# A change to a kernel

A Trainium2 kernel in raw Bass. Each change is traced through the code before it is run; then its result is given, and at the end why.

## The inputs

From the reference program:

~~~python
D_MODEL = 1024
BATCH = 1
SEQ = 256
DEPTH = 2
RET_HEADS = 8
RET_DK = 64
RET_DV = D_MODEL // RET_HEADS
RET_CHUNK = 128
RET_ROPE_BASE = 10000.0
ATT_HD = 64
ATT_HEADS = D_MODEL // ATT_HD
ATT_KV_HEADS = 4
WINDOW = 128
ATT_BLOCK = 128
ROPE_DIMS = ATT_HD // 4
ROPE_THETA = 500000.0
PEER_HEADS = 8
PEER_NKEYS = 128
PEER_EXPERTS = PEER_NKEYS * PEER_NKEYS
PEER_QDIM = 256
PEER_TOPK = 16
PEER_CHUNK = 128
EPS = 1e-6
NEG_INF = -1e30
kernel_name = "hybrid_retention_swa_peer_adaln"
_drawn_inputs = setup_inputs
def setup_inputs(seed: int = 0) -> dict:
    key = jax.random.key(seed)
    ks = jax.random.split(key, 18)
    D = D_MODEL
    in_w = 2 * RET_HEADS * RET_DK + 2 * RET_HEADS * RET_DV + ATT_HEADS * ATT_HD + 2 * ATT_KV_HEADS * ATT_HD + 2 * D
    nrm = jax.random.normal
    x = nrm(ks[0], (BATCH, SEQ, D), jnp.float32)
    c = nrm(ks[1], (BATCH, D), jnp.float32)
    positions = (jnp.arange(SEQ, dtype=jnp.int32)[None, :]
                 + jax.random.randint(ks[2], (BATCH, 1), 0, 1024, dtype=jnp.int32))
    ada_w = nrm(ks[3], (DEPTH, D, 6 * D), jnp.float32) * (0.2 * D ** -0.5)
    ada_b = nrm(ks[4], (DEPTH, 6 * D), jnp.float32) * 0.1
    norm1_g = 1.0 + 0.05 * nrm(ks[5], (DEPTH, D), jnp.float32)
    norm2_g = 1.0 + 0.05 * nrm(ks[6], (DEPTH, D), jnp.float32)
    w_in = nrm(ks[7], (DEPTH, D, in_w), jnp.float32) * D ** -0.5
    ret_gn_g = 1.0 + 0.05 * nrm(ks[8], (DEPTH, RET_HEADS * RET_DV), jnp.float32)
    sinks = 0.5 * nrm(ks[9], (DEPTH, ATT_HEADS), jnp.float32)
    w_out = nrm(ks[10], (DEPTH, D, D), jnp.float32) * D ** -0.5
    peer_wq = nrm(ks[11], (DEPTH, D, PEER_HEADS * PEER_QDIM), jnp.float32) * D ** -0.5
    peer_k1 = nrm(ks[12], (DEPTH, PEER_HEADS, PEER_NKEYS, PEER_QDIM // 2), jnp.float32) * (PEER_QDIM // 2) ** -0.5
    peer_k2 = nrm(ks[13], (DEPTH, PEER_HEADS, PEER_NKEYS, PEER_QDIM // 2), jnp.float32) * (PEER_QDIM // 2) ** -0.5
    peer_u = nrm(ks[14], (DEPTH, PEER_EXPERTS, D), jnp.float32) * D ** -0.5
    peer_v = nrm(ks[15], (DEPTH, PEER_EXPERTS, D), jnp.float32) * PEER_HEADS ** -0.5
    final_g = 1.0 + 0.05 * nrm(ks[16], (D,), jnp.float32)
    return {"x": x, "c": c, "positions": positions, "ada_w": ada_w, "ada_b": ada_b,
            "norm1_g": norm1_g, "norm2_g": norm2_g, "w_in": w_in, "ret_gn_g": ret_gn_g,
            "sinks": sinks, "w_out": w_out, "peer_wq": peer_wq, "peer_k1": peer_k1,
            "peer_k2": peer_k2, "peer_u": peer_u, "peer_v": peer_v, "final_g": final_g}
def setup_inputs(seed=0):
    import zlib
    import numpy as np
    out = dict(_drawn_inputs(seed))
    spreads = {}
    factors = {'norm1_g': 5.647, 'norm2_g': 5.557, 'ret_gn_g': 8.0, 'sinks': 32.762}
    for name, (base, spread) in spreads.items():
        noise = np.random.default_rng([zlib.crc32(name.encode()), seed]).standard_normal(out[name].shape)
        drawn = base * np.exp(spread * noise) if base else spread * noise
        out[name] = __import__('jax').numpy.asarray(drawn.astype(out[name].dtype))
    for name, factor in factors.items():
        out[name] = (out[name] * factor).astype(out[name].dtype)
    return out
~~~

## The kernel

This version passes the check below. Parts that the changes do not touch are left out, as marked.

~~~python
from contextlib import ExitStack
import concourse.bass as bass
import concourse.mybir as mybir
import numpy as np
F32 = mybir.dt.float32
F32R = mybir.dt.float32r
F16 = mybir.dt.float16
I32 = mybir.dt.int32
U32 = mybir.dt.uint32
ALU = mybir.AluOpType
ACT = mybir.ActivationFunctionType
AX_X = mybir.AxisListType.X
ds = bass.ds
P = 128
D = 1024
SEQ = 256
DEPTH = 2
EPS = 1e-6
KC = D // P
TB = SEQ // P
RH, RDK, RDV = 8, 64, 128
# ... lines 22 to 25 left out
PH, NKEYS, TOPK = 8, 128, 16
UNITS = TB * PH
# ... lines 28 to 30 left out
N_WIN = 52
N_ROT = 9
GA_RAW = 41
N_WOUT, N_WQ, N_U, N_V = KC, 2 * PH, NKEYS, NKEYS
# ... lines 35 to 37 left out
B_U = B_WQ + N_WQ
B_V = B_U + N_U
N_TOKEN = C_AQ - C_RV + C_GB - C_AV
E_WIN = N_WIN - N_TOKEN
E_WQ, E_U, E_ALL = E_WIN, E_WIN + N_WQ, E_WIN + N_WQ + N_U
N_BLOCKS = B_V + N_V
RING = 4
LONG = 16
N_MOD = 6 * KC
SH1, SC1, G1, SH2, SC2, G2 = range(0, N_MOD, KC)
MOD_FIRST = 2 * KC
MOD_GROUP = 4
MOD_V = G2
# ... lines 51 to 57 left out
N_GATE = SEQ // BATCH
POOL_TOK, ACT_TOK = 3, 4
GATE_SCALE = 1024.0
N_SPARSE = 32
SPARSE_LAYERS = (1,)
N_PICK = PH * TOPK
SP_GROUPS = P // N_SPARSE
SP_STEPS = N_PICK // SP_GROUPS
SP_SLOTS = 4
# ... lines 67 to 74 stand in the diff
W_PT0 = W_DS
W_HF = W_DS + RH * DW
W_SQ = W_HF + KC * SEQ
W_JUNK = W_SQ
W_ROT = W_SQ + 1024
W_DECAY = W_SQ + KC * SEQ
W_S0 = W_DECAY
W_PT1 = W_DECAY
W_TRIG = W_DECAY + RH * DW
# ... lines 84 to 86 left out
W_S1 = W_VTOK + TB * VW
# ... lines 88 to 99 left out
N_PROD = N_U - M_PROD
# ... lines 101 to 111 left out
    return PH * half + 2 * pair + one, 2 * pair + half
def sparse(l):
    return l in SPARSE_LAYERS
def dense_tokens(l):
    return SEQ - N_SPARSE if sparse(l) else SEQ
def n_gate(l):
    return dense_tokens(l) // BATCH
def gates_before(l):
    return sum(n_gate(a) for a in range(l))
# ... lines 121 to 129 stand in the diff
K_ALL = K_SEL + N_SPARSE
V_N1, V_N2, V_GN, V_FIN = 0, 16, 32, 48
V_ADAB = 56
V_SINK = V_ADAB + DEPTH * N_MOD
V_C = V_SINK + DEPTH * AH
V_ALL = V_C + KC
TWO_PI_1 = 6.28125
TWO_PI_2 = float(np.float32(2 * np.pi - 6.28125))
TWO_PI_3 = float(np.float32(2 * np.pi - 6.28125 - np.float64(np.float32(2 * np.pi - 6.28125))))
# ... lines 139 to 144 left out
class Steps:
    def __init__(self, eng, sem):
        self.eng, self.sem, self.n, self.shift = eng, sem, 0, 0
# ... lines 148 to 151 left out
    def wait(self, value=None):
        self.eng.wait_ge(self.sem, self.n + self.shift if value is None else value)
    def link(self, ins):
        self.done(ins)
        self.wait()
    def loop(self, count, per, body, first=0):
        start = self.n
        with self.eng.Fori(first, count) as i:
            self.shift = (i - first) * per if per else 0
            body(i)
            assert self.n - start == per, (self.n - start, per)
        self.n, self.shift = start + (count - first) * per, 0
def build(nc, x, c, positions, consts, decay, mask, vectors, ada, win, wout, wq, keys, u, v, u_rows, out):
    ctx = ExitStack()
    with ctx:
        def sb(name, shape, dt=F32):
            return ctx.enter_context(nc.sbuf_tensor(name, shape, dt))
        def sem(name):
            return ctx.enter_context(nc.semaphore(name))
        big = sb("big", [P, NKEYS * SEQ])
        xT = sb("xT", [P, KC, SEQ])
        h_both = sb("h_both", [P, 2, KC, SEQ], F32R)
        h_hi, h_lo = h_both[:, 0], h_both[:, 1]
# ... lines 175 to 182 stand in the diff
        mod_ring1 = hot2[:].rearrange("p s b n -> p s (b n)")
        con = sb("con", [P, K_ALL])
        vec = sb("vec", [P, V_ALL])
        mod = sb("mod", [P, DEPTH, N_MOD])
        alpha = sb("alpha", [P, KC])
        rt = sb("rt", [P, 3, SEQ])
        mod_sum = sb("mod_sum", [P, 2 * MOD_GROUP])
        small = sb("small", [P, 2, 4, AH])
        moment = sb("moment", [P, 4, TB * RH])
        acted = sb("acted", [P, 2, SEQ])
        iota16 = sb("iota16", [P, NKEYS], F16)
        row16 = sb("row16", [P, SEQ], F16)
        neg = sb("neg", [P, N_GATE, ACT_TOK])
        cond_t = sb("cond_t", [P, KC])
        spare = sb("spare", [P, 2 * N_PICK + 3 * SP_STEPS])
        ident_r = sb("ident_r", [P, P], F32R)
        ps = ctx.enter_context(nc.psum_tensor("ps", [P, 8, 512], F32))
# ... lines 200 to 202 left out
        sel = con[:, K_SEL:K_SEL + N_SPARSE]
        picked = spare[:, 0:2 * N_PICK].rearrange("p (a k) -> p a k", a=2)
        spread = spare[:, 2 * N_PICK:2 * N_PICK + 2 * SP_STEPS].rearrange("p (a k) -> p a k", a=2)
        dots = spare[:, 2 * N_PICK + 2 * SP_STEPS:]
        h_tok = cond
        def words(at, *shape):
            n = int(np.prod(shape))
            ap = big[:, at:at + n]
# ... lines 211 to 220 left out
        vtok = words(W_VTOK, TB, VW)
# ... lines 222 to 225 left out
        ro_tok = words(W_HF, TB * RH, RDV)
# ... lines 227 to 240 left out
        mixed = words(0, D)
# ... lines 242 to 250 left out
        hi_ready, lo_ready, block_done, out_taken = map(sem, ("hi_ready", "lo_ready", "block_done", "out_taken"))
        small_in, vec_in, x_in, c_in, pos_in = map(sem, ("small_in", "vec_in", "x_in", "c_in", "pos_in"))
        act_step, vec_step, unit_step = map(sem, ("act_step", "vec_step", "unit_step"))
        sig_c, cond_ready, angles, trig_made, trig_out, trig_in = map(sem, (
# ... lines 255 to 262 left out
        x_ready, sq_ready, ssq_ready, root_ready, scaled_x, hhi_ready, h_ready = map(sem, (
            "x_ready", "sq_ready", "ssq_ready", "root_ready", "scaled_x", "hhi_ready", "h_ready"))
        wide_copied = sem("wide_copied")
        swap_in = [sem(f"swap_in{s}") for s in range(2)]
        sin_done, rotated, v_copied = map(sem, ("sin_done", "rotated", "v_copied"))
        ret_scored, ret_decayed, ret_out, ret_copied = map(sem, ("ret_scored", "ret_decayed", "ret_out", "ret_copied"))
        gn_shift = sem("gn_shift")
        gn_mean, gn_sq, gn_std, gn_normed, gn_turned, gn_scaled, gates_in = map(sem, (
            "gn_mean", "gn_sq", "gn_std", "gn_normed", "gn_turned", "gn_scaled", "gates_in"))
        att_taken, mix_done = map(sem, ("att_taken", "mix_done"))
        att_scored, att_max, att_exp, att_prob, att_turned, att_copied, att_out = map(sem, (
            "att_scored", "att_max", "att_exp", "att_prob", "att_turned", "att_copied", "att_out"))
        att_masked = sem("att_masked")
        merged, mhi_ready, mlo_ready = map(sem, ("merged", "mhi_ready", "mlo_ready"))
        score_ready, score_copied = map(sem, ("score_ready", "score_copied"))
        shifted, exped, gates_ready, choice_turned, choices_ready = map(sem, (
            "shifted", "exped", "gates_ready", "choice_turned", "choices_ready"))
        hot1_ready, hot2_pool, hot2_act, hot2_dve, gate_mat, gate_used = map(sem, (
# ... lines 281 to 287 stand in the diff
        tok_spread = sem("tok_spread")
        row_in = [sem(f"row_in{a}") for a in range(SP_SLOTS)]
        result, stored = map(sem, ("result", "stored"))
# ... lines 291 to 296 stand in the diff
            def load(src, i, j, base, l):
                n = base + RING * i + j
                ge(sp, lo_ready, n - RING + 1)
                sp.dma_start(raw[:, j, :], src(l, RING * i + j)).then_inc(raw_in[j], 16)
            ada_all = ada.rearrange("l n p d -> (l n) p d")
            def mod_load(n, s, used):
                ge(sp, mod_used, used)
                sp.dma_start(mod_ring1[:, s, :], ada_all[n]).then_inc(mod_in1[s], 16)
            def swap(l, g):
                c, half = (2 * g, RDK // 2) if g < 4 else (C_AQ + 2 * (g - 4), AHD // 8)
                ge(sp, rotated, N_ROT * l + g - 1)
                sp.wait_ge(out_taken, l * EV + evicted(c + 1) + 1)
                for at in (0, half, RDK, RDK + half):
                    to = at + half if at % RDK == 0 else at - half
                    sp.dma_start(rot_tmp[to:to + half, g % 2], pj[at:at + half, c:c + 2, :]).then_inc(swap_in[g % 2], 16)
            def mods_first(g, which):
                for a in range(2):
                    n = (SH1, SC1)[which] + 2 * g + a
                    s = MOD_GROUP * g + 2 * which + a
                    by_pe = which and g >= PE_GROUP
# ... lines 317 to 322 left out
            sp.dma_start(xT[:], x).then_inc(x_in, 16)
            for which in range(2):
                mods_first(0, which)
            mods_first(2, 1)
            for which in range(2):
                mods_first(1, which)
# ... lines 329 to 338 left out
            srcs = [(N_WIN, lambda l, m: win[l, m]), (N_WOUT, lambda l, m: wout[l, m]),
                    (N_WQ, lambda l, m: wq[l, m]), (N_U, lambda l, m: u[l, m]), (N_V, lambda l, m: v[l, m])]
            for l in range(DEPTH):
                base = l * N_BLOCKS
                for q, (count, src) in enumerate(srcs):
                    first = 0
# ... lines 345 to 348 left out
                    if q == 0:
                        if l:
                            for j in range(RING):
                                load(src, 0, j, base, l)
                            sp.wait_ge(block_done, l * N_BLOCKS)
# ... lines 354 to 366 left out
                        first = N_WIN // RING
                    if q == 1:
# ... lines 369 to 371 left out
                        first = N_WOUT // RING
                    if q == 4 and l + 1 < DEPTH:
# ... lines 374 to 386 left out
                        first = n_both
                    if q == 3 and sparse(l):
# ... lines 389 to 392 left out
                        for g in range(SP_GROUPS - 1):
                            sp.dma_start(h_tok[N_SPARSE * g:N_SPARSE * (g + 1), :], h_tok[P - N_SPARSE:P, :]).then_inc(tok_spread, 16)
# ... lines 395 to 398 left out
                        for g in range(SP_GROUPS):
                            sp.dma_start(spread[N_SPARSE * g:N_SPARSE * (g + 1)],
                                         picked[P - N_SPARSE:P, :, SP_STEPS * g:SP_STEPS * (g + 1)]).then_inc(picks_spread, 16)
                        first = SPREAD_AT
# ... lines 403 to 406 left out
                    if q == 1:
                        sp.wait_ge(att_out, TB * (l + 1))
# ... lines 409 to 442 left out
        def _(act):
            st = Steps(act, act_step)
            def round_hi(n, j):
                act.wait_ge(raw_in[j], (n - j) * (16 // RING) + 16)
                ge(act, block_done, n - 1)
                nc.scalar.copy(w_hi[:, j % 2, :], raw[:, j, :]).then_inc(hi_ready, 1)
            def take(n, dst, func, j):
                act.wait_ge(block_done, n + 1)
                nc.scalar.activation(dst, bank(E[j % 2])[:, 0:SEQ], func).then_inc(out_taken, 1)
# ... lines 452 to 458 left out
            def squares(q):
                if q == 0:
                    root_table()
                for k in range(KC):
# ... lines 463 to 465 left out
                    else:
                        act.wait_ge(x_ready, KC * (q - 1) + k + 1)
                    nc.scalar.activation(sq[:, k, :], xT[:, k, :], ACT.Square).then_inc(sq_ready, 1)
# ... lines 469 to 485 left out
            for l in range(DEPTH):
                norm(2 * l, SH1, l * N_BLOCKS)
                def copy_v(f):
                    act.wait_ge(block_done, l * N_BLOCKS + C_RV + 4 * (f + 1))
                    for t in range(TB):
                        nc.scalar.copy(vtok[:, t, V_HALF * f:V_HALF * (f + 1)], bank((E, M)[f][t])).then_inc(v_copied, 1)
                def copy_av():
                    act.wait_ge(block_done, l * N_BLOCKS + C_GB)
                    nc.scalar.copy(vtok[:, :, D:VW], bank(M[1]).rearrange("p (t n) -> p t n", t=TB)).then_inc(v_copied, 1)
# ... lines 495 to 500 left out
                def square(g):
                    act.wait_ge(gn_mean, 4 * l + g + 1)
                    for i in range(4 * g, 4 * g + 4):
                        nc.scalar.activation(junk, ro_tok[:, i, :], ACT.Square, bias=moment[:, 1, i:i + 1],
                                             accum_out=moment[:, 2, i:i + 1]).then_inc(gn_sq, 1)
                        act.wait_ge(gn_sq, TB * RH * l + i + 1)
# ... lines 507 to 522 left out
                def exps(b, g):
                    w = P * (b + 1)
                    sm = small[:, b]
                    if g == 0:
                        act.wait_ge(att_max, TB * l + b + 1)
# ... lines 528 to 545 left out
                for m in range(N_WIN):
# ... lines 547 to 549 left out
                    if wide(l, m):
                        act.wait_ge(block_done, n + 1)
                        nc.scalar.copy(pj[:, m:m + 1, :], bank(E[m % 2])[:, SEQ:2 * SEQ]).then_inc(wide_copied, 1)
                    elif not (C_RV <= m < C_AQ or C_AV <= m < C_GB):
                        if wide(l, m - 1):
                            act.wait_ge(out_taken, l * EV + evicted(m))
# ... lines 556 to 587 left out
                    if m in (41, 42):
                        gb = pj[:, C_GB + 4 * (m - 41):C_GB + 4 * (m - 40), :]
                        act.wait_ge(out_taken, l * EV + evicted(GA_RAW))
# ... lines 591 to 596 left out
                act.wait_ge(block_done, l * N_BLOCKS + N_WIN)
# ... lines 598 to 606 left out
                def copy_scores(pair):
                    for g in (2 * pair, 2 * pair + 1):
                        act.wait_ge(score_ready, 8 * l + g + 1)
                        unit = PH * (g % 2) + 2 * pair
                        nc.scalar.copy(score[:, unit:unit + 2, :],
                                       bank(M[g % 2]).rearrange("p (a n) -> p a n", a=2)).then_inc(score_copied, 1)
# ... lines 613 to 622 left out
                def hot(b):
# ... lines 624 to 630 left out
                    st.wait()
# ... lines 632 to 640 left out
                nd = dense_tokens(l)
# ... lines 642 to 645 left out
                for m in range(N_U):
# ... lines 647 to 657 left out
                    act.wait_ge(block_done, n + 1)
# ... lines 659 to 664 left out
                    nc.scalar.activation(o, bank(E[m % 2])[:, 0:nd], ACT.Gelu).then_inc(out_taken, 1)
                    if m == 2:
                        copy_scores(3)
                    if sparse(l) and m in (TOK_AT + 2, TOK_AT + 3):
# ... lines 669 to 672 left out
                        nc.scalar.copy(h_tok[P - N_SPARSE:P, 512 * half:512 * (half + 1)], bank(M[half])[P - N_SPARSE:P]).then_inc(tok_copied, 1)
# ... lines 674 to 682 left out
                def outputs(i, end=False):
                    for j in range(RING):
                        m = RING * i + j
                        n = l * N_BLOCKS + B_V + m
                        if not (end and j >= 2):
                            act.wait_ge(block_done, n + 1)
                            round_p(m + 2, j % 2)
                        if not (end and (j == 3 or j == 2 and l == DEPTH - 1)):
                            round_hi(n + 2, (j + 2) % RING)
                act.wait_ge(producted, (l + 1) * N_PROD)
                if sparse(l):
                    st.loop(SP_ACT_AT // RING, 0, outputs)
                    act.wait_ge(row_used, SP_STEPS)
# ... lines 696 to 701 left out
                for g in range(0 if sparse(l) else 4):
                    if g < 3:
                        act.wait_ge(y_done, 3 * l + g + 1)
                    else:
                        act.wait_ge(block_done, (l + 1) * N_BLOCKS)
                    nc.scalar.activation(words(W_PJ, 4, 512)[:, g, :], bank(Y[2 * (g % 2) + g // 2]), ACT.Copy,
                                         scale=1.0 / GATE_SCALE).then_inc(y_copied, 1)
# ... lines 709 to 711 left out
        def _(dve):
            st = Steps(dve, vec_step)
            us = Steps(dve, unit_step)
            tt, ts, stt = nc.vector.tensor_tensor, nc.vector.tensor_scalar, nc.vector.scalar_tensor_tensor
            def low(n, j):
                dve.wait_ge(hi_ready, n + 1)
                tt(w_lo[:, j % 2, :], raw[:, j, :], w_hi[:, j % 2, :].bitcast(F32), ALU.subtract).then_inc(lo_ready, 1)
# ... lines 719 to 727 left out
            def angle(a, half):
# ... lines 729 to 740 left out
                else:
                    ts(sinw, ang, PI_SAFE, -PI_SAFE, ALU.min, ALU.max).then_inc(angles, 1)
# ... lines 743 to 746 left out
                    ts(cosw, ang, PI_SAFE, -PI_SAFE, ALU.min, ALU.max).then_inc(angles, 1)
# ... lines 748 to 765 left out
            def h_low(q, sh, k):
                dve.wait_ge(hhi_ready, KC * q + k + 1)
                stt(h_lo[:, k, :], hf[:, k, :], mod[:, q // 2, sh + k:sh + k + 1], h_hi[:, k, :].bitcast(F32),
                    ALU.add, ALU.subtract).then_inc(h_ready, 1)
            def first_mods(g):
                by_pe = g >= PE_GROUP
                mine = 2 if by_pe else MOD_GROUP
                at = MOD_GROUP * (g % 2)
                for j in range(mine):
                    dve.wait_ge(mod_in0[MOD_GROUP * g + j], 16)
                    row = mod_first[:, MOD_GROUP * g + j, :]
                    nc.vector.tensor_tensor_reduce(row, row, cond[:], 1.0, 0.0, ALU.mult, ALU.add,
                                                   mod_sum[:, at + j:at + j + 1]).then_inc(mod_used, MOD_GROUP // mine)
# ... lines 779 to 808 left out
            for l in range(DEPTH):
# ... lines 810 to 812 left out
                def rotate(g):
# ... lines 814 to 825 left out
                    st.wait()
                    tt(x2, x2, rot_tmp[:, g % 2], ALU.add).then_inc(rotated, 1)
# ... lines 828 to 851 left out
                def shift(b):
                    sm = small[:, b]
                    dve.wait_ge(att_masked, 8 * (TB * l + b + 1))
                    st.done(ts(sm[:, 1, :], sm[:, 0, :], -1.0, None, ALU.mult))
                    tt(sm[:, 3, :], sink, sm[:, 0, :], ALU.subtract).then_inc(att_max, 1)
                def probs(b, g):
# ... lines 858 to 860 left out
                    dve.wait_ge(att_exp, 4 * (TB * l + b) + g + 1)
# ... lines 862 to 866 left out
                def take_att(b):
                    dve.wait_ge(att_out, TB * l + b + 1)
# ... lines 869 to 873 left out
                def merge(g):
# ... lines 875 to 877 left out
                    dve.wait_ge(out_taken, l * EV + evicted(C_RG + 2 * g + 1) + 1)
# ... lines 879 to 883 left out
                    tt(h2, h2, r2, ALU.add).then_inc(merged, 1)
# ... lines 885 to 895 left out
                def add_wide(m):
                    at = [j for j in range(N_WIN) if wide(l, j)].index(m)
                    dve.wait_ge(wide_copied, at + 1)
                    tt(pj[:, m, :], pj[:, m, :], bank(E[m % 2])[:, 0:SEQ], ALU.add).then_inc(out_taken, 1)
# ... lines 900 to 945 left out
                for k in range(KC):
                    if k < KC - 2:
                        dve.wait_ge(mix_done, 3 * l + k // 2 + 1)
                    else:
                        dve.wait_ge(block_done, l * N_BLOCKS + B_WQ)
                    stt(xT[:, k, :], bank(4 + k // 2)[:, SEQ * (k % 2):SEQ * (k % 2 + 1)],
                        mod[:, l, G1 + k:G1 + k + 1], xT[:, k, :], ALU.mult, ALU.add).then_inc(x_ready, 1)
# ... lines 953 to 1011 left out
                nd = dense_tokens(l)
# ... lines 1013 to 1018 left out
                n0 = l * N_BLOCKS + B_U
# ... lines 1020 to 1033 left out
                def weigh(b, products):
                    if b == 0:
                        dve.wait_ge(ones_ready, (l + 1) * ((N_PROD + 3) // 4))
                        dve.wait_ge(out_taken, l * EV + E_U + M_PROD)
# ... lines 1038 to 1045 left out
                def product(m, weighed):
                    dve.wait_ge(out_taken, l * EV + E_U + m + 1)
                    if weighed:
                        dve.wait_ge(gate_used, gates_before(l) + weighed)
                    tt(acts[:, m, 0:nd], acts[:, m, 0:nd], acted[:, m % 2, 0:nd], ALU.mult).then_inc(producted, 1)
                def low_p(m, s):
                    dve.wait_ge(phi_ready, l * N_V + m + 1)
                    tt(p_lo[:, s, 0:nd], acts[:, ds(m, 1), 0:nd].rearrange("p a t -> p (a t)"),
                       p_hi[:, s, 0:nd].bitcast(F32), ALU.subtract).then_inc(plo_ready, 1)
                def stage_picks():
                    tail = slice(P - N_SPARSE, P)
                    a1, a2, g = (res[tail, a, PH:2 * PH, :].rearrange("p h k -> p (h k)") for a in range(3))
                    number, weight = picked[tail, 0, :], picked[tail, 1, :]
                    us.done(stt(number, a2, float(NKEYS), a1, ALU.mult, ALU.add))
                    us.link(ts(weight, g, GATE_SCALE, None, ALU.mult))
                    ts(number.bitcast(U32), number, float(l * NKEYS * NKEYS), None, ALU.add).then_inc(picks_ready, 1)
                def dot(j):
# ... lines 1063 to 1066 left out
                    nc.vector.tensor_tensor_reduce(row, row, h_tok[:], 1.0, 0.0, ALU.mult, ALU.add,
# ... lines 1068 to 1071 left out
                def mix(j):
                    n = SP_STEPS + j
                    dve.wait_ge(row_in[n % SP_SLOTS], 16 * (n // SP_SLOTS + 1))
                    row = rows_in[n % SP_SLOTS]
                    if j == 0:
                        dve.wait_ge(sp_weighed, 1)
                        ts(mixed, row, dots[:, j:j + 1], None, ALU.mult).then_inc(row_used, 1)
                    else:
                        dve.wait_ge(row_used, n)
                        stt(mixed, row, dots[:, j:j + 1], mixed, ALU.mult, ALU.add).then_inc(row_used, 1)
                weighed = products = 0
                for m in range(N_U):
                    low(n0 + m + 1, (n0 + m + 1) % RING)
# ... lines 1085 to 1089 left out
                    if m == N_U1 - 1:
                        us.wait()
                        us.link(tt(shift_w, gt, gt[:, :, 0:1].broadcast_to([P, UNITS, TOPK]), ALU.subtract))
                        nc.vector.tensor_copy(gt, shift_w).then_inc(shifted, 1)
                    if m == N_U1:
                        dve.wait_ge(exped, l + 1)
                        us.link(nc.vector.tensor_reduce(sums, gt, AX_X, ALU.add))
                        us.link(nc.vector.reciprocal(sums, sums))
                        tt(gt, gt, sums.unsqueeze(2).broadcast_to([P, UNITS, TOPK]), ALU.mult).then_inc(gates_ready, 1)
                        if sparse(l):
                            dve.wait_ge(gates_ready, l + 1)
                            stage_picks()
                    if m == TURN_AT + 1:
                        dve.wait_ge(choice_turned, l + 1)
                        turned_gate = bank(M[1])[:, 0:SEQ]
                        us.done(nc.vector.tensor_copy(row16[:], bank(M[0])[:, SEQ:2 * SEQ]))
                        nc.vector.tensor_copy(rt[:, 1, :], bank(M[0])[:, 0:SEQ]).then_inc(choices_ready, 1)
                        us.link(ts(gate16[:, 1, :], turned_gate, GATE_SCALE, None, ALU.mult))
                        us.link(stt(gate16[:, 0, :], turned_gate, GATE_SCALE, gate16[:, 1, :], ALU.mult, ALU.subtract))
                        ts(neg[:], rt[:, 2, :].rearrange("p (b t) -> p b t", t=BATCH)[:, :, POOL_TOK:POOL_TOK + ACT_TOK], -2.0, None,
# ... lines 1110 to 1112 left out
                        products += 1
                    for b in range(n_gate(l)):
                        if gate_after(l, b) == m - 1:
                            weigh(b, products)
                            weighed += 1
                        if gate_after(l, b) - 1 == m:
                            hot(b)
                assert weighed == n_gate(l)
                low_p(0, 0)
                product(N_U - 1, weighed)
                dve.wait_ge(producted, (l + 1) * N_PROD)
                n0 = l * N_BLOCKS + B_V
                def outputs(i, ada_on=False, end=False):
                    for j in range(RING):
                        if not (end and j == RING - 1):
                            low_p(RING * i + j + 1, (j + 1) % 2)
                        if not (end and j == RING - 1 and l == DEPTH - 1):
                            low(n0 + RING * i + j + 1, (j + 1) % RING)
                        if ada_on and j % 2:
                            mod_block(j // 2, i * 16 + 16 * (MOD_WIN // 2 + 1))
                        if sparse(l):
                            for k in range(SP_STEPS):
                                if dot_at(k) == RING * i + j:
                                    dot(k)
                                if mix_at(k) == RING * i + j:
                                    mix(k)
                            if RING * i + j == SP_ACT_AT:
                                weigh_dots()
                    if ada_on:
                        mod_bias(2 * i + MOD_V, 2 * i + MOD_V + 2)
                first = 0
                if l + 1 < DEPTH:
                    first = (DEPTH * N_MOD - MOD_V) // 2
                    st.loop(first, 1, lambda i: outputs(i, True))
                if sparse(l):
                    for i in range(N_V // RING - 1):
                        outputs(i)
                else:
                    st.loop(N_V // RING - 1, 0, outputs, first=first)
                outputs(N_V // RING - 1, end=True)
                if l + 1 < DEPTH:
                    gains(l + 1, V_N1 + KC * (l + 1), SC1, 0, KC)
                else:
# ... lines 1156 to 1173 stand in the diff
        @block.tensor
        def _(pe):
            mm, turn = nc.tensor.matmul, nc.tensor.transpose
            def project(n, e, j, both=False, nd=SEQ):
                s = j % 2
                pe.wait_ge(hi_ready, n + 1)
                ge(pe, out_taken, e - 1)
                o = bank(E[s])[:, 0:nd]
                for k in range(KC):
                    w = w_hi[:, s, P * k:P * (k + 1)]
                    if both:
                        mm(bank(E[s]).rearrange("p (a t) -> p a t", a=2), w, h_both[:, :, k, :], start=(k == 0), stop=False,
                           skip_group_check=True)
                    else:
                        mm(o, w, h_hi[:, k, 0:nd], start=(k == 0), stop=False)
                        mm(o, w, h_lo[:, k, 0:nd], start=False, stop=False)
                pe.wait_ge(lo_ready, n + 1)
                for k in range(KC):
                    last = mm(o, w_lo[:, s, P * k:P * (k + 1)], h_hi[:, k, 0:nd], start=False, stop=(k == KC - 1),
                              skip_group_check=both)
                last.then_inc(block_done, 1)
            def first_scales(g):
# ... lines 1196 to 1198 left out
                for a in range(2):
                    for k in range(KC):
                        last = mm(bank(4 + g - PE_GROUP)[:, a:a + 1], mod_first[:, MOD_GROUP * g + 2 + a, P * k:P * (k + 1)],
                                  cond_t[:, k:k + 1], start=(k == 0), stop=(k == KC - 1))
                last.then_inc(scale_made, 1)
            def project_pair(q, n, e):
                o = [bank(E[s])[:, 0:SEQ] for s in range(2)]
                def with_hi(s, k):
                    mm(o[s], w_hi[:, s, P * k:P * (k + 1)], h_hi[:, k, :], start=(k == 0), stop=False)
                def with_lo(s, k):
                    return mm(o[s], w_hi[:, s, P * k:P * (k + 1)], h_lo[:, k, :], start=False, stop=(k == KC - 1))
                def low_with_hi(s, k):
                    mm(o[s], w_lo[:, s, P * k:P * (k + 1)], h_hi[:, k, :], start=False, stop=False)
                pe.wait_ge(hi_ready, n + 2)
                ge(pe, out_taken, e)
                pe.wait_ge(lo_ready, n + 1)
# ... lines 1215 to 1224 left out
                with_lo(0, KC - 1).then_inc(block_done, 1)
                pe.wait_ge(lo_ready, n + 2)
                for k in range(KC):
                    low_with_hi(1, k)
                with_lo(1, KC - 1).then_inc(block_done, 1)
            def stage(l, base, first, count):
                def body(i, first, blocks):
                    for j in range(blocks):
                        m = base + first + blocks * i + j
                        project(l * N_BLOCKS + m, l * EV + evicted(m), (first + j) % RING, nd=dense_tokens(l))
                ahead = count if count < 2 * LONG else count % LONG
                body(0, first, ahead)
                if count > ahead:
                    with pe.Fori(0, count // LONG) as i:
                        body(i, first + ahead, LONG)
            def square_sum(q, k):
                pe.wait_ge(sq_ready, KC * q + k + 1)
                last = mm(bank(E[1])[:, 0:SEQ], ones, sq[:, k, :], start=(k == 0), stop=(k == KC - 1))
# ... lines 1243 to 1249 left out
            for l in range(DEPTH):
                project_pair(2 * l, l * N_BLOCKS, l * EV)
                def project_v(m):
# ... lines 1253 to 1255 left out
                    def part(t, c, w, h):
                        return mm(o[t], h[:, 2 * q + c, P * t:P * (t + 1)], w[:, s, V_HALF * c:V_HALF * (c + 1)],
                                  start=(q == 0 and c == 0 and w is w_hi and h is h_hi),
                                  stop=(q == 3 and c == 1 and w is w_lo))
                    pe.wait_ge(hi_ready, n + 1)
                    for t in range(TB):
                        if f == 0 and q == 0:
                            pe.wait_ge(out_taken, l * EV + C_RV - 1 + t)
# ... lines 1264 to 1266 left out
                    pe.wait_ge(lo_ready, n + 1)
# ... lines 1268 to 1270 left out
                    last.then_inc(block_done, 1)
                def project_av(m):
                    n = l * N_BLOCKS + m
                    s, r = m % 2, m - C_AV
                    def part(t, c, w, h):
                        return mm(bank(M[1])[:, SEQ * t:SEQ * (t + 1)], h[:, 4 * r + c, P * t:P * (t + 1)],
                                  w[:, s, SEQ * c:SEQ * (c + 1)],
                                  start=(r == 0 and c == 0 and t == 0 and w is w_hi and h is h_hi),
                                  stop=(r == 1 and c == 3 and w is w_lo), skip_group_check=True)
                    pe.wait_ge(hi_ready, n + 1)
# ... lines 1281 to 1286 left out
                    pe.wait_ge(lo_ready, n + 1)
# ... lines 1288 to 1290 left out
                    last.then_inc(block_done, 1)
# ... lines 1292 to 1341 left out
                def turn_p(b, g):
                    hs = 4 // (b + 1)
                    pe.wait_ge(att_prob, 4 * (TB * l + b) + (g * hs + hs - 1) // 4 + 1)
# ... lines 1345 to 1352 left out
                def att_sum(b):
                    pe.wait_ge(att_copied, 12 * l + 4 * b + 4 * (b + 1))
                    if b:
                        pe.wait_ge(att_masked, 8 * TB * (l + 1))
# ... lines 1357 to 1390 left out
                for k in range(N_WOUT):
                    n = l * N_BLOCKS + B_WOUT + k
                    s = k % 2
                    begin, close = k == 0, k == N_WOUT - 1
                    pe.wait_ge(hi_ready, n + 1)
                    pe.wait_ge(mlo_ready, 4 * l + k // 2 + 1)
                    def part(m, which):
                        w = (w_hi, w_hi, w_lo)[which][:, s, P * m:P * (m + 1)]
                        hi, lo = (h_hi[:, k, :], h_lo[:, k, :]) if k >= 2 else (p_hi[:, k, :], p_lo[:, k, :])
                        return mm(bank(4 + m // 2)[:, SEQ * (m % 2):SEQ * (m % 2 + 1)], w, (hi, lo, hi)[which],
                                  start=begin and which == 0 and m % 2 == 0, stop=close and which == 2,
                                  skip_group_check=True)
                    if close:
                        pe.wait_ge(lo_ready, n + 1)
# ... lines 1405 to 1410 left out
                    else:
# ... lines 1412 to 1414 left out
                        pe.wait_ge(lo_ready, n + 1)
                        for m in range(KC):
                            last = part(m, 2)
                    last.then_inc(block_done, 1)
                pe.wait_ge(out_taken, l * EV + E_WIN)
                for k in range(KC):
                    square_sum(2 * l + 1, k)
                project_pair(2 * l + 1, l * N_BLOCKS + B_WQ, l * EV + E_WQ)
                def scores(pair):
                    if pair == 0:
                        pe.wait_ge(keys_in, 16 * (l + 1))
                    pe.wait_ge(out_taken, l * EV + E_WQ + 4 * pair + 4)
                    for g in (2 * pair, 2 * pair + 1):
                        if g >= 2:
                            pe.wait_ge(score_copied, 8 * l + g - 1)
                        for a in range(4):
                            h, side, t = 2 * pair + a // 2, a % 2, g % 2
                            last = mm(bank(M[g % 2])[:, P * a:P * (a + 1)], qt[:, 2 * h + side, P * t:P * (t + 1)],
                                      kt[:, 2 * h + side, :], start=True, stop=True)
                        last.then_inc(score_ready, 1)
                for m in range(2, N_WQ):
                    project(l * N_BLOCKS + B_WQ + m, l * EV + E_WQ + m, m % RING)
                    if m in (5, 9, 13):
                        scores((m - 5) // 4)
                for m in range(2):
                    project(l * N_BLOCKS + B_U + m, l * EV + E_U + m, m % RING, nd=dense_tokens(l))
                scores(3)
                def turn_tokens():
                    pe.wait_ge(score_copied, 8 * (l + 1))
                    pe.wait_ge(ident_ready, 1)
                    for k in range(KC):
                        for h in (h_hi, h_lo):
                            last = mm(bank(M[k // 4])[:, P * (k % 4):P * (k % 4 + 1)], h[:, k, SEQ - P:SEQ], ident_r[:],
                                      start=(h is h_hi and k % 4 == 0), stop=(h is h_lo and k % 4 == 3), skip_group_check=True)
                    last.then_inc(tok_turned, 1)
                if sparse(l):
# ... lines 1451 to 1455 left out
                def gate(b):
# ... lines 1457 to 1463 left out
                    for h in range(2):
                        for t in range(BATCH // 2):
                            o = bank(2 + 2 * (b % 2) + h)[:, P * t:P * (t + 1)]
                            k = BATCH // 2 * h + t
                            for c in (1, 0):
                                last = mm(o, hot2h[:, b % 2, k, c, :], hot1h[:, b % 2, k, :], start=(c == 1), stop=(c == 0))
                    last.then_inc(gate_mat, 1)
                for m in range(N_U1, N_U):
                    project(l * N_BLOCKS + B_U + m, l * EV + E_U + m, m % RING, nd=dense_tokens(l))
                    if m == TURN_AT:
                        pe.wait_ge(gates_ready, l + 1)
                        pe.wait_ge(score_copied, 8 * (l + 1))
                        if sparse(l):
                            pe.wait_ge(tok_copied, 2)
                        for a in range(3):
                            for t in range(TB):
                                o = bank(M[a // 2])[:, SEQ * (a % 2) + P * t:SEQ * (a % 2) + P * (t + 1)]
                                last = turn(o, res[:, a, PH * t:PH * (t + 1), :].rearrange("p a k -> p (a k)"), ident)
                        last.then_inc(choice_turned, 1)
                    for b in range(n_gate(l)):
                        if gate_after(l, b) == m:
                            if b == 0:
                                pe.wait_ge(choices_ready, 2 * (l + 1))
                            gate(b)
                nd = dense_tokens(l)
                def part(s, t, f, which, begin, close):
# ... lines 1490 to 1499 stand in the diff
                        n = l * N_BLOCKS + B_V + m
                        s = j % 2
                        pe.wait_ge(hi_ready, n + 1)
                        pe.wait_ge(phi_ready, l * N_V + m + 1)
                        for which in range(3):
                            if which == 1:
                                pe.wait_ge(plo_ready, l * N_V + m + 1)
# ... lines 1507 to 1537 stand in the diff
                pe.wait_ge(lo_ready, n + 1)
                q = 2 * l + 2
# ... lines 1540 to 1548 stand in the diff
                for f in range(2):
                    for t in range(TB):
                        for which in range(3):
                            last = part(1, t, f, which, False, which == 2)
                        if f and t:
                            last.then_inc(block_done, 1)
                        else:
                            last.then_inc(y_done, 1)
                for k in range(KC + 2):
                    if k < KC:
                        pe.wait_ge(y_copied, 4 * l + (4 if k >= KC // 2 else 2))
                        if k >= 2:
                            pe.wait_ge(x_ready, KC * (q - 1) + k - 1)
                        for t in range(TB):
                            src = words(W_PJ, 4, 512)[:, 2 * (k // 4) + t, P * (k % 4):P * (k % 4 + 1)]
                            last = turn(bank(M[k % 2])[:, P * t:P * (t + 1)], src, ident)
                        last.then_inc(y_turned, 1)
                    if k >= 2:
                        square_sum(q, k - 2)
def constants():
# ... lines 1569 to 1579 left out
    con[:, K_SEL:K_SEL + N_SPARSE] = np.tile(np.eye(N_SPARSE), (SP_GROUPS, 1))
# ... lines 1581 to 1588 left out
def kernel(x, c, positions, ada_w, ada_b, norm1_g, norm2_g, w_in, ret_gn_g, sinks, w_out,
# ... lines 1590 to 1596 left out
    def blocks(w):
# ... lines 1598 to 1603 left out
    at, start = {}, 0
    for name, w in widths.items():
        at[name] = np.arange(start, start + w)
        start += w
    heads = [h for a in (0, 8) for j in range(4) for h in (a + j, a + 4 + j)]
    at["aq"] = at["aq"].reshape(AH, AHD)[heads].reshape(-1)
    order = np.concatenate([at[n] for n in ("rq", "rk", "rv", "aq", "ak", "av", "gb", "ga", "rg")])
    win = blocks(arr["w_in"][:, :, order])
    rv, av = (arr["w_in"][:, :, at[n]] for n in ("rv", "av"))
# ... lines 1613 to 1647 left out
~~~

## The check

Each version is built for the chip and then run in the instruction-level simulator with its race detector on. The run must end, and the outputs must be finite and agree with the reference within bounds. A version can fail by a data race, a semaphore race, a deadlock, NaN or inf, wrong values, a read of memory that it has not written, or a refusal by the build. The simulator fills memory that was never written with NaN and refuses most reads of bytes that still belong to an earlier tile.

## Change 1, to the kernel above

~~~diff
--- before.py
+++ after.py
@@ -67,8 +67,9 @@
 SPREAD_AT = 19
 TOK_SPREAD_AT = 4
 TOK_AT = 7
-DOT_FIRST, MIX_FIRST, SP_SUM_AT = 2, 49, 96
-SP_ACT_AT = 48
+DOT_FIRST, MIX_FIRST, SP_SUM_AT = 2, 61, 120
+SP_ACT_AT = 60
+N_NARROW = 2
 W_PJ = 0
 W_DS = W_PJ + N_WIN * SEQ
 DW = SEQ + P
@@ -121,9 +122,9 @@
 def gate_after(l, b):
     return G_FIRST + b * 50 // n_gate(l)
 def dot_at(j):
-    return DOT_FIRST + 4 * j // 3
+    return DOT_FIRST + 57 * j // (SP_STEPS - 1)
 def mix_at(j):
-    return MIX_FIRST + 4 * j // 3
+    return MIX_FIRST + 57 * j // (SP_STEPS - 1)
 K_ID, K_ONE, K_IOTA = 0, 128, 256
 K_FR, K_FA, K_EPS = 384, 385, 386
 K_SEL = 388
@@ -175,8 +176,8 @@
         raw = sb("raw", [P, RING, D])
         w_hi = sb("w_hi", [P, 2, D], F32R)
         w_lo = sb("w_lo", [P, 2, D], F32R)
-        p_hi = sb("p_hi", [P, 2, SEQ], F32R)
-        p_lo = sb("p_lo", [P, 2, SEQ], F32R)
+        p_both = sb("p_both", [P, 2, 2, SEQ], F32R)
+        p_hi, p_lo = p_both[:, :, 0], p_both[:, :, 1]
         cond = sb("cond", [P, D])
         hot1 = sb("hot1", [P, 2, BATCH, NKEYS])
         hot2 = sb("hot2", [P, 2, BATCH, NKEYS])
@@ -281,7 +282,7 @@
             "hot1_ready", "hot2_pool", "hot2_act", "hot2_dve", "gate_mat", "gate_used"))
         ones_ready, score_used, producted = map(sem, ("ones_ready", "score_used", "producted"))
         phi_ready, plo_ready = map(sem, ("phi_ready", "plo_ready"))
-        y_done, y_copied, y_turned = map(sem, ("y_done", "y_copied", "y_turned"))
+        y_done, y_copied, y_turned, y_low = map(sem, ("y_done", "y_copied", "y_turned", "y_low"))
         ident_ready, picks_ready, picks_spread = map(sem, ("ident_ready", "picks_ready", "picks_spread"))
         tok_turned, tok_copied, row_used, sp_gelu, sp_weighed = map(sem, (
             "tok_turned", "tok_copied", "row_used", "sp_gelu", "sp_weighed"))
@@ -291,6 +292,7 @@
         EV = E_ALL
         bank = lambda b: ps[:, b, :]
         E, M, Y = (0, 1), (2, 3), (4, 5, 6, 7)
+        YC = (1, 0, 2, 3, 4, 5, 6, 7)
         block = ctx.enter_context(nc.Block())
         @block.sync
         def _(sp):
@@ -1156,18 +1158,22 @@
                     st.link(ts(alpha[:], vec[:, V_FIN:V_FIN + KC], RSTD_FACTOR, None, ALU.mult))
                 if sparse(l):
                     st.link(ts(mod[:, l, G2:G2 + KC], mod[:, l, G2:G2 + KC], 1.0 / GATE_SCALE, None, ALU.mult))
+                    dve.wait_ge(block_done, (l + 1) * N_BLOCKS - N_NARROW)
+                    for k in range(KC):
+                        stt(xT[:, k, :], bank(YC[k])[:, nd:nd + SEQ], mod[:, l, G2 + k:G2 + k + 1], xT[:, k, :],
+                            ALU.mult, ALU.add).then_inc(y_low, 1)
+                    dve.wait_ge(y_low, KC)
                 for k in range(KC):
                     if not sparse(l):
                         dve.wait_ge(y_turned, KC * l + k + 1)
-                        y = bank(M[k % 2])[:, 0:SEQ]
+                        y, to = bank(M[k % 2])[:, 0:SEQ], xT[:, k, :]
                     else:
-                        if k < KC - 2:
-                            dve.wait_ge(y_done, 3 * l + k // 2 + 1)
+                        if k < KC - 1:
+                            dve.wait_ge(y_done, 3 * l + k + 1)
                         else:
                             dve.wait_ge(block_done, (l + 1) * N_BLOCKS)
-                        y = bank(Y[k // 2])[:, SEQ * (k % 2):SEQ * (k % 2 + 1)]
-                    stt(xT[:, k, :], y, mod[:, l, G2 + k:G2 + k + 1], xT[:, k, :],
-                        ALU.mult, ALU.add).then_inc(x_ready, 1)
+                        y, to = bank(YC[k])[:, 0:nd], xT[:, k, 0:nd]
+                    stt(to, y, mod[:, l, G2 + k:G2 + k + 1], to, ALU.mult, ALU.add).then_inc(x_ready, 1)
             rstd_chain(2 * DEPTH)
             for k in range(KC):
                 scale(k).then_inc(result, 1)
@@ -1490,10 +1496,34 @@
                     pp, vv = ((p_hi, w_hi), (p_lo, w_hi), (p_hi, w_lo))[which]
                     return mm(bank(Y[2 * t + f]), pp[:, s, P * t:P * (t + 1)], vv[:, s, 512 * f:512 * (f + 1)],
                               start=begin, stop=close, skip_group_check=True)
-                def part_y(s, c, which, begin):
+                def part_y(s, c, which):
                     pp, vv = ((p_hi, w_hi), (p_lo, w_hi), (p_hi, w_lo))[which]
-                    return mm(bank(Y[c // 2])[:, SEQ * (c % 2):SEQ * (c % 2) + nd], vv[:, s, P * c:P * (c + 1)], pp[:, s, 0:nd],
-                              start=begin and c % 2 == 0, stop=False, skip_group_check=True)
+                    return mm(bank(YC[c])[:, 0:nd], vv[:, s, P * c:P * (c + 1)], pp[:, s, 0:nd],
+                              start=False, stop=False, skip_group_check=True)
+                def both_y(s, c, begin):
+                    return mm(bank(YC[c])[:, 0:2 * nd].rearrange("p (a t) -> p a t", a=2), w_hi[:, s, P * c:P * (c + 1)],
+                              p_both[:, s, :, 0:nd], start=begin, stop=False, skip_group_check=True)
+                def outputs_y(i, blocks, first=False, narrow=None):
+                    for j in range(blocks):
+                        m = RING * i + j
+                        n = l * N_BLOCKS + B_V + m
+                        s = j % 2
+                        begin = first and j == 0
+                        pe.wait_ge(hi_ready, n + 1)
+                        pe.wait_ge(plo_ready, l * N_V + m + 1)
+                        if j == narrow:
+                            for which in range(2):
+                                for c in range(KC):
+                                    part_y(s, c, which)
+                        else:
+                            for c in (2, 3, 4, 5, 6, 7, 0, 1):
+                                if begin and c == 0:
+                                    pe.wait_ge(out_taken, l * EV + E_U + N_U)
+                                both_y(s, c, begin)
+                        pe.wait_ge(lo_ready, n + 1)
+                        for c in range(KC):
+                            last = part_y(s, c, 2)
+                        last.then_inc(block_done, 1)
                 def outputs(i, blocks, first=False):
                     for j in range(blocks):
                         m = RING * i + j
@@ -1507,31 +1537,28 @@
                             if which == 2:
                                 pe.wait_ge(lo_ready, n + 1)
                             begin = first and j == 0 and which == 0
-                            if sparse(l):
-                                for c in range(KC):
-                                    last = part_y(s, c, which, begin)
-                            else:
-                                for t in range(TB):
-                                    for f in range(2):
-                                        last = part(s, t, f, which, begin, False)
+                            for t in range(TB):
+                                for f in range(2):
+                                    last = part(s, t, f, which, begin, False)
                         last.then_inc(block_done, 1)
                 def sum_mixed():
                     pe.wait_ge(row_used, 2 * SP_STEPS)
                     for c in range(KC):
-                        at = SEQ * (c % 2) + nd
-                        mm(bank(Y[c // 2])[:, at:at + N_SPARSE], mixed[:, P * c:P * (c + 1)], sel, start=False, stop=False,
+                        mm(bank(YC[c])[:, 2 * nd:2 * nd + N_SPARSE], mixed[:, P * c:P * (c + 1)], sel, start=False, stop=False,
                            skip_group_check=True)
-                outputs(0, RING, first=True)
                 if sparse(l):
+                    outputs_y(0, RING, first=True)
                     with pe.Fori(1, SP_SUM_AT // RING) as i:
-                        outputs(i, RING)
+                        outputs_y(i, RING)
                     sum_mixed()
                     with pe.Fori(SP_SUM_AT // RING, N_V // RING - 1) as i:
-                        outputs(i, RING)
+                        outputs_y(i, RING)
+                    outputs_y(N_V // RING - 1, RING - 1, narrow=RING - N_NARROW)
                 else:
+                    outputs(0, RING, first=True)
                     with pe.Fori(1, N_V // RING - 1) as i:
                         outputs(i, RING)
-                outputs(N_V // RING - 1, RING - 1)
+                    outputs(N_V // RING - 1, RING - 1)
                 n = (l + 1) * N_BLOCKS - 1
                 pe.wait_ge(hi_ready, n + 1)
                 pe.wait_ge(plo_ready, (l + 1) * N_V)
@@ -1540,9 +1567,8 @@
                 if sparse(l):
                     for c in range(KC):
                         for which in range(3):
-                            last = part_y(1, c, which, False)
-                        if c % 2:
-                            last.then_inc(block_done if c == KC - 1 else y_done, 1)
+                            last = part_y(1, c, which)
+                        last.then_inc(block_done if c == KC - 1 else y_done, 1)
                     for k in range(KC):
                         square_sum(q, k)
                     continue
~~~

### Trace

1. Hunks in order.
- Constants: `MIX_FIRST` becomes 61, `SP_SUM_AT` 120, `SP_ACT_AT` 60; `N_NARROW = 2` is new.
- `dot_at` and `mix_at` now step by `57 * j // (SP_STEPS - 1)`.
- `p_hi` and `p_lo` become views of `p_both` [P, 2, 2, SEQ].
- Semaphore `y_low` and bank order `YC = (1, 0, 2, ..., 7)` are added.
- DVE tail of the sparse layer: a first pass reads `bank(YC[k])[:, nd:nd + SEQ]`, a second reads `[:, 0:nd]`; the waits on `y_done` are renumbered.
- PE: `part_y`, `both_y` and `outputs_y` use eight banks, one per c; `sum_mixed` writes columns 448:480; the last block increments `y_done` once per c.

2. Schedule constants. `SP_STEPS` is 128 / (128 / 32) = 32. `dot_at(0)` = 2, `dot_at(16)` = 31, `dot_at(31)` = 59. `mix_at(0)` = 61, `mix_at(31)` = 118. Does DVE finish the dots before ACT needs them? ACT runs 15 trips (blocks 0 to 59), then `act.wait_ge(row_used, SP_STEPS)`. DVE reaches dot 31 at block 59 after `low_p(60)`, and ACT's rounding up to p block 61 in those trips covers that. `weigh_dots()` at block 60 needs `low_p(61)`, also already rounded. The first mix, at 61, follows it. No cycle appears among the printed waits; the gather lines are left out.

3. `sum_mixed`. PE waits `row_used` at 64 before block 120. DVE's last mix is at 118 and needs only `low_p(119)`, whose `round_p(119)` waits for completion of block 117. PE has completed through 119, so DVE is not held by the waiting PE. This closes.

4. `p_both`. The size is 2 * 2 * 256 words, equal to the two removed buffers. `p_hi[:, s, 0:nd]` is slot s, half 0; `p_lo[:, s, 0:nd]` is half 1. Both keep their names, and `low_p` and the ACT rounding write them. `p_both[:, s, :, 0:nd]` is a [128, 2, 224] moving operand: 448 columns, within 512. The dense `part` still takes `pp[:, s, P*t:...]`, of unit step.

5. Are p_hi and p_lo both present when `both_y` reads them? `pe.wait_ge(plo_ready, l * N_V + m + 1)` follows `low_p(m)`, which subtracts the rounded high part and therefore comes after it. For m = 1, `low_p(1)` comes in DVE's block 0 iteration and depends on no completion of block 1. Slot reuse is held by ACT's `block_done` wait before `round_p(m + 2)`. No deadlock.

6. Columns and written bits with nd = 224. `both_y` with `start=True` clears the bits of the whole bank over its four quadrants and writes 0:448: columns 0:224 hold hi times hi, 224:448 hold lo times hi. The later `part_y(s, c, 2)` adds to 0:224. `sum_mixed` writes 448:480, where the bits are clear, so it overwrites stale contents, as the Trainium skill's PSUM page describes. No other matmul of the group uses those columns. For narrow blocks, `which` 0, 1 and 2 all add into 0:224. DVE reads 224:480, which is 256 columns: 224 low sums and 32 sparse sums, matching tokens 0:223 and 224:255. Then `[:, 0:nd]` is added. The arithmetic is right.

7. Are the newly used banks free at the first `both_y`? Banks 2 to 5 held the gates; DVE issues every `weigh` before `low_p(0, 0)`, whose increment PE awaits. DVE is a FIFO queue, and banks 4 and 5 depend on the same order. The body of `weigh` is left out. Banks 1 and 0 are written last in the c order, after `pe.wait_ge(out_taken, l * EV + E_U + N_U)`, so ACT's last Gelu reads are complete. This closes.

8. Counts at the tail. `outputs_y(31, 3, narrow=2)` makes m = 124 and 125 wide and m = 126 narrow; the explicit final block is m = 127. After m = 125 `block_done` is `(l + 1) * N_BLOCKS - 2`, exactly DVE's wait. No matmul writes columns 224:480 afterwards. By words, the low pass is ordered.

9. By bank the question differs: can PE write a bank while DVE reads it? After m = 125, DVE reads `bank(YC[k])[:, 224:480]` for k = 0 to 7. PE goes on to m = 126, with `part_y` writing `bank(YC[c])[:, 0:224]` for c = 0 to 7, three rounds, then m = 127. PE's waits there are `hi_ready`, `plo_ready` and `lo_ready`. `y_low` is awaited only by DVE itself. Nothing makes m = 126 or m = 127 wait for these reads, and DVE's wait does not cover those two blocks.

10. Might some indirect order separate them? DVE's last `low_p(127)` increments `plo_ready` to the final value and precedes the low pass in program order. It releases m = 127 before the low pass; it does not hold m = 127 until the reads end. ACT's `round_p(127)` needs m = 125 done, so DVE arrives at the low pass while PE has m = 126 or m = 127 to run. On k = 0, for instance, DVE streams columns 224:480 of bank 1 while PE may write columns 0:224 of bank 1, over all 128 partitions. The Trainium skill says of PSUM that a TensorE write and a VectorE read in one bank and quadrant collide even at disjoint columns, that hardware does not arbitrate, and that readers get wrong data. The suspicion stands.

11. Second pass. `y_done` holds 3 from layer 0; k = 0 waits for 4 and k = 6 for 10, matching one increment per c for seven c's, and k = 7 waits on `block_done`. PE is by then in another bank. `dve.wait_ge(y_low, KC)` orders the xT rereads. This pass is clean by bank.

12. Square sums. `square_sum(q, 0)` starts bank 1. It waits `sq_ready`, which follows `x_ready` from k = 0, the second pass's last DVE read of bank 1. The second pass's later DVE reads use banks 0 and 2 to 7. The swap in `YC` closes this.

13. Forecast. Column arithmetic, semaphore counts and the schedule hold. The fault met first is the unordered PSUM bank access of step 9: DVE's low pass against PE's narrow blocks 126 and 127. Values by word should be right, so a checker that looks only at bytes would let it through; that is the remaining doubt. A bank-aware race check should report a conflict.

Verdict before the run: it fails with a data race (chance of passing: 30 in 100).

### Result

The version failed with a data race.

~~~text
PsumBankConflict: PSUM bank conflict (core 0): DVE READ(ps) and the earlier PE WRITE(ps) both use PSUM bank 1, partitions 0-31, and nothing orders them: the earlier instruction is PE instruction #14455 and engine DVE is only synchronized with PE instructions through #14428.
Prior Instruction I-20588 :  PE Matmult out=[dt.float32@ps_set+512:[[4096, 128], [1, 224]]] in=[dt.float32r@p_both_set+512:[[1024, 128], [1, 224]], dt.float32r@w_lo_set+1024:[[2048, 128], [1, 128]]] start_tensor_calc=False stop_tensor_calc=False tile_size=(128, 128) tile_position=(0, 0)  update:S[y_done]++1
Current Instruction I-9794 : DVE TensorScalarPtr wait:S[block_done]>=662 out=[dt.float32@xT_set:[[2048, 128], [1, 256]]] in=[dt.float32@ps_set+736:[[4096, 128], [1, 256]], dt.float32@mod_set+88:[[96, 128], [1, 1]], dt.float32@xT_set:[[2048, 128], [1, 256]]] op0=AluOpType.mult reverse0=False op1=AluOpType.add reverse1=False apply_transpose=False is_tensor_scalar_addr=False is_scalar_tensor_tensor=True is_tensor_tensor_scan=False negate_second_output=False  update:S[y_low]++1
~~~

## Trying a fix

Step 9 found it. PE #14455, block 127's y_done matmul into bank 1 columns 0:224, is unordered with DVE's 224:480 read; block_done>=662 reaches only #14428, 27 matmuls earlier. Block 126's first write to each bank must await that bank's y_low increment, keeping the narrow blocks.

~~~diff
--- before.py
+++ after.py
@@ -1515,4 +1515,6 @@
                             for which in range(2):
                                 for c in range(KC):
+                                    if which == 0:
+                                        pe.wait_ge(y_low, c + 1)
                                     part_y(s, c, which)
                         else:
~~~

Every bank's low read now ends before block 126 writes there, and block 127 follows in PE order. The new risk is a deadlock, but DVE reaches the low pass after low_p(127), whose round_p(127) and round_hi need only block 125 done. Only one layer is sparse, so y_low starts at zero. The second pass already awaits each bank's last write. A value fault hidden behind the stop remains possible. Chance of passing: 87 in 100.

The patched version passed the check.

The pass confirms that the `y_low` waits order the low reads before the narrow writes and that no deadlock follows; the patched version was not run on a chip. It cures the fault and gives up block 126's freedom to start on a bank before DVE has read it. No other printed place needs mending. "need only block 125 done" is too narrow: `round_hi` also waits on `raw_in[j]`. The bodies of `round_p` and `ge` are left out, so the argument against a deadlock rested partly on lines that are not printed.

## Why change 1 failed

The deciding rule, in the message and in the Trainium skill's PSUM page, goes by bank and quadrants, not by addresses. Before the change, in the tail of the sparse layer, DVE read a bank only after the `y_done` or `block_done` increment that followed PE's last output write there. A run on the chip would be harmed if the accesses overlap: the page reports a hardware error and mostly wrong data for colliding readers.

The trace in hindsight. Steps 9 and 10 decided it, in what they say of the missing order. A conflict with m = 126 is likely too, but is not the pair named.

There are false steps. Step 3 says that the last mix "needs only `low_p(119)`". `mix(31)` also waits on `row_in` and on `row_used` at 63, and the preceding `low` waits on `hi_ready`. The conclusion on the PE wait is not upset, since the run reached the tail.

Step 1 says that the last block increments `y_done` once per c, but c = 7 increments `block_done`, as step 11 has it. Step 8 says that no matmul writes columns 224:480 afterwards, but `square_sum` writes columns 0:256 of bank 1; step 12 shows that those writes come after DVE's reads of that bank.

Step 10's "so DVE arrives at the low pass while PE has m = 126 or m = 127 to run" does not follow, since `round_p(127)` sets only the earliest time of arrival; the message lists the write of m = 127 as the earlier access.

Step 7 rested partly on the left-out body of `weigh`, and step 2 on the left-out gather lines. The pass of the patched version bears out the values by word, and the failing run settles step 13's doubt: the checker does count banks, not just bytes.

To carry over. When VectorE or ScalarE begins to read or write part of a PSUM bank before TensorE has finished with that bank, check for a wait that holds TensorE's later writes to the same bank and quadrants, even at disjoint columns, until that access is done. A semaphore showing that the read columns are final does not order those writes.
